# A change to a kernel

A Trainium2 kernel in raw Bass. Each change is traced through the code before it is run; then its result is given, and at the end why.

## The inputs

From the reference program:

~~~python
D_MODEL = 1024
BATCH = 1
SEQ = 512
DEPTH = 1
D_MIX = D_MODEL
D_GROUP = D_MIX // 4
HEAD_DIM = 64
N_HEADS = D_GROUP // HEAD_DIM
Q_BLOCK = 128
RWKV_LORA = 32
CONV_WIDTH = 4
LRU_C = 8.0
RMS_EPS = 1e-6
GN_EPS = 64e-5
N_RWKV_SHIFT = 3 * D_GROUP + 2 * RWKV_LORA
N_IN = 14 * D_GROUP + N_HEADS + 2 * RWKV_LORA
DEPTH_2 = 2
GRID_W = 64
CTX_LEN = 256
N_MIXERS = 4
GROUP_W = D_MODEL // N_MIXERS
MIX_W = N_MIXERS * GROUP_W
N_FOURIER = GROUP_W // HEAD_DIM
N_DIFF = GROUP_W // HEAD_DIM
DIFF_QK = HEAD_DIM // 2
DIFF_V = HEAD_DIM
N_NA = GROUP_W // HEAD_DIM
NA_KH_MAX = 8
NA_KW = 16
N_GMLP = GROUP_W // HEAD_DIM
CHUNK = 128
D_FF = 2816
CONV_W = 3
ROPE_BASE = 10000.0
EPS = 1e-6
IN_W = GROUP_W + 3 * GROUP_W + 3 * GROUP_W + 2 * GROUP_W
_drawn_inputs = setup_inputs
def setup_inputs(seed=0):
    out = dict(first_inputs(seed))
    for name, value in second_inputs(seed + 1).items():
        if name != "x":
            out[name + "_2"] = value
    return out
def setup_inputs(seed=0):
    import zlib
    import numpy as np
    out = dict(_drawn_inputs(seed))
    spreads = {}
    factors = {'rwkv_w2': 8.0,
     'rwkv_a0': 4.527,
     'rwkv_a2': 4.866,
     'rwkv_k_k': 4.205,
     'rwkv_k_a': 3.335,
     'rwkv_ln_g': 4.309,
     'rwkv_ln_b': 8.0,
     'lru_b_a': 8.0,
     'lru_b_x': 8.0,
     'g_mix_2': 8.0,
     'g_ffn_2': 6.663,
     'diff_qn_2': 8.0,
     'diff_kn_2': 8.0,
     'diff_lam_2': 8.0,
     'diff_subln_2': 64.0,
     'na_qn_2': 8.0,
     'na_kn_2': 8.0,
     'na_rpb_2': 64.0,
     'gmlp_norm_2': 8.0,
     'gmlp_b_2': 8.0,
     'ffn_conv_b_2': 7.089}
    for name, (base, spread) in spreads.items():
        noise = np.random.default_rng([zlib.crc32(name.encode()), seed]).standard_normal(out[name].shape)
        drawn = base * np.exp(spread * noise) if base else spread * noise
        out[name] = jnp.asarray(drawn.astype(out[name].dtype))
    for name, factor in factors.items():
        out[name] = (out[name] * factor).astype(out[name].dtype)
    return out
~~~

## The kernel

This version passes the check below. Parts that the changes do not touch are left out, as marked.

~~~python
from contextlib import ExitStack
import numpy as np
import concourse.bass as bass
from concourse import mybir
F32 = mybir.dt.float32
F32R = mybir.dt.float32r
ALU = mybir.AluOpType
ACT = mybir.ActivationFunctionType
AX = mybir.AxisListType.X
ds = bass.ds
P = 128
D = 1024
KD = D // P
S = 512
C = 256
NT = S // P
# ... lines 17 to 19 left out
H = 4
HD = 64
R = 32
FF = 2816
KF = FF // P
# ... lines 25 to 27 left out
PAD = 4
RING = 4
# ... lines 30 to 39 left out
CONST, CONST_FIRST = {}, {}
# ... lines 41 to 74 left out
        self.sem = ctx.enter_context(nc.semaphore(name))
        self.n = 0
        self.base = 0
    def up(self, instruction, by=1):
        instruction.then_inc(self.sem, by)
        self.n += by
        return self.n
def start_phase(K):
    for s in K.signals.values():
        s.base = s.n
def link(eng, signal, instruction):
    eng.wait_ge(signal.sem, signal.up(instruction))
def exp_and_log(act):
    act.preload_act_table_set("natural_log_exp_and_others")
def meet(K):
    goal = K.met.n + 4
    @K.block.tensor
    def _(e):
        e.drain().then_inc(K.met.sem, 1)
        e.wait_ge(K.met.sem, goal)
    @K.block.vector
    def _(e):
        e.drain().then_inc(K.met.sem, 1)
        e.wait_ge(K.met.sem, goal)
    @K.block.scalar
    def _(e):
        e.drain().then_inc(K.met.sem, 1)
        e.wait_ge(K.met.sem, goal)
    @K.block.gpsimd
    def _(e):
        e.drain().then_inc(K.met.sem, 1)
        e.wait_ge(K.met.sem, goal)
    K.met.n = goal
    start_phase(K)
def arena(K, ctx, name, shape, dtype=F32):
    K.serial += 1
    return ctx.enter_context(K.nc.sbuf_tensor(f"{name}_{K.serial}", shape, dtype))
def arena_pair(K, ctx, name, shape):
    return arena(K, ctx, name + "_high", shape, F32R), arena(K, ctx, name + "_low", shape, F32R)
def three_products(pe, out, lhs, rhs, first, last):
    (lh, ll), (rh, rl) = lhs, rhs
    pe.matmul(out, lh, rh, start=first, stop=False, skip_group_check=True)
    pe.matmul(out, lh, rl, start=False, stop=False, skip_group_check=True)
    return pe.matmul(out, ll, rh, start=False, stop=last, skip_group_check=True)
def const(K, name, rows=slice(0, P)):
# ... lines 120 to 124 left out
def prm(K, name, col=0, n=1, rows=slice(0, P)):
    a = PRM[name][0] + col
    return K.prm[rows, a:a + n]
def row(K, name, first=0, n=G):
    a = ROW[name][0] + first
    return K.rows_first[:, a:a + n] if a < ROWS_FIRST else K.rows[:, a - ROWS_FIRST:a - ROWS_FIRST + n]
def stream_weights(K, n_units):
    @K.block.sync
    def _(sp):
        for j in range(RING):
            sp.dma_start(K.ring[:, j], K.w_units[j]).then_inc(K.slot_full[j].sem, 16)
        with sp.Fori(0, n_units // RING - 1) as i:
            for j in range(RING):
                sp.wait_ge(K.unit_used.sem, i * RING + j + 1)
                sp.dma_start(K.ring[:, j], K.w_units[ds(i * RING + (j + RING), 1)]
                             .rearrange("u p n -> (u p) n")).then_inc(K.slot_full[j].sem, 16)
# ... lines 141 to 147 stand in the diff
    with ExitStack() as ctx:
        sq, rstd = room or (arena(K, ctx, "squares", [P, KD, S]),
                            arena(K, ctx, "rstd", [P, max(c0 + w for c0, w, _, _ in parts)]))
        @K.block.scalar
        def _(act):
            exp_and_log(act)
            for n, (c0, w, _, shift) in enumerate(parts):
                if n:
                    act.wait_ge(low_ready.sem, low_ready.base + n * KD)
# ... lines 157 to 159 left out
                link(act, K.act_step, act.activation(rstd[:, c0:c0 + w], K.ps[n][:, 0:w], ACT.Ln,
                                                     bias=K.eps[:, 0:1], scale=1.0 / D))
# ... lines 162 to 170 left out
        def _(pe):
            for n, (c0, w, _, _) in enumerate(parts):
                for k in range(KD):
                    pe.wait_ge(square.sem, square.base + n * KD + k + 1)
                    mm = pe.matmul(K.ps[n][:, 0:w], const(K, "ones"), sq[:, k, 0:w],
                                   start=(k == 0), stop=(k == KD - 1))
                stat.up(mm)
        @K.block.vector
        def _(dve):
            for n, (c0, w, gain, shift) in enumerate(parts):
# ... lines 181 to 185 left out
                for k in range(KD if split else 0):
                    dve.wait_ge(high_ready.sem, high_ready.base + n * KD + k + 1)
                    low, high = dst[1][:, k, c0:c0 + w], dst[0][:, k, c0:c0 + w].bitcast(F32)
                    if shift is None:
                        low_ready.up(dve.tensor_tensor(low, sq[:, k, 0:w], high, ALU.subtract))
# ... lines 191 to 199 stand in the diff
            high_ready.up(act.copy(dst[0][:, k, 0:w], src[:, k, 0:w]))
    @K.block.vector
# ... lines 202 to 209 stand in the diff
    if guard:
        act.wait_ge(K.unit_done.sem, i * RING + (K.unit_done.base + j - 1))
# ... lines 212 to 238 stand in the diff
            q = first + j
            pe.wait_ge(K.unit_used.sem, i * RING + (q + 1))
# ... lines 241 to 288 stand in the diff
    def _(pe):
        for j in range(units):
            q = first + j
            pe.wait_ge(K.unit_used.sem, q + 1)
            for m in range(tiles):
                for kk in range(2):
                    k, c = 2 * j + kk, slice(kk * S, kk * S + S)
                    mm = three_products(pe, K.ps[m][:, :], tuple(x[:, k, m * P:m * P + P] for x in moving),
                                        (K.w_high[:, q % 2, c], K.w_low[:, q % 2, c]), k == 0, k == KD - 1)
                if j == units - 1:
# ... lines 299 to 322 stand in the diff
    scored, max_ready, exped, weighted, turned_up, turned_out, mixed, put = (K.signals[n] for n in (
        "scored", "max_ready", "exped", "weighted", "turned_up", "turned_out", "mixed", "put"))
# ... lines 325 to 330 left out
    with ExitStack() as ctx:
# ... lines 332 to 337 left out
        def score_tile(t, c, a, b):
            first = slot * ((t * n_comp + c) % 2)
            return K.psum[:, first + a:first + b]
        @K.block.tensor
        def _(pe):
# ... lines 343 to 364 left out
            def mix(t):
# ... lines 366 to 368 left out
                tiles = items[t]["tiles"]
# ... lines 370 to 383 left out
        def _(dve):
            def maxima(t):
                kw, bias = items[t]["kw"], items[t]["bias"]
# ... lines 387 to 416 left out
            def output(t):
                dve.wait_ge(mixed.sem, mixed.base + t + 1)
                src = K.ps[out_bank + t % 2][:, 0:HD]
# ... lines 420 to 460 left out
    def _(pe):
        for u in range(2):
            for n, m in enumerate(tiles):
                mm = pe.transpose(K.ps[u][:, n * P:n * P + P], y[:, m, u * P:u * P + P], const(K, "ident"))
            turned_up.up(mm)
    @K.block.vector
    def _(dve):
        for u in range(2):
            dve.wait_ge(turned_up.sem, turned_up.base + u + 1)
            put_done.up(put(dve, u, K.ps[u][:, 0:len(tiles) * P]))
    meet(K)
def forgetting_attention(K, p, v, y):
    gates, = (K.signals[n] for n in ("prepared",))
    rows = slice(64, 64 + H)
    with ExitStack() as ctx:
# ... lines 476 to 479 left out
        def _(dve):
# ... lines 481 to 484 left out
            dve.wait_ge(K.signals["soft"].sem, K.signals["soft"].base + 1)
# ... lines 486 to 490 left out
        def _(act):
            exp_and_log(act)
            act.wait_ge(gates.sem, gates.base + 1)
            for func, scale, bias in ((ACT.Abs, 1.0, 0.0), (ACT.Exp, -1.0, 0.0)):
                link(act, K.act_step, act.activation(a[rows, :], a[rows, :], func, scale=scale))
            K.signals["soft"].up(act.activation(a[rows, :], a[rows, :], ACT.Ln, bias=K.one[rows, 0:1]))
# ... lines 497 to 619 left out
    conv, gated, rate_ready, done = (K.signals[n] for n in ("prepared", "scored", "exped", "weighted"))
# ... lines 621 to 629 left out
        def _(pool):
            K.loaded_late.up(pool.dma_start(w[:, :, :], K.lru_w_dram.rearrange("p (a b) -> p a b", a=4)), 16)
# ... lines 632 to 655 left out
        def _(pe):
            pe.wait_ge(K.loaded_late.sem, w_value)
            for i in range(2):
                pe.wait_ge(conv.sem, conv.base + i + 1)
                pe.matmul(K.ps[2 * i][:, :], w[:, i], xc[:, i], start=True, stop=True)
                gated.up(pe.matmul(K.ps[2 * i + 1][:, :], w[:, 2 + i], xc[:, i], start=True, stop=True))
# ... lines 662 to 685 left out
def rwkv(K, p, y):
    sig = K.signals
    with ExitStack() as ctx:
# ... lines 689 to 705 left out
        def _(pool):
            K.loaded_late.up(pool.dma_start(lora[:, :], K.lora_dram), 16)
        lora_value = K.loaded_late.n
        mixed, low_ready, projected, act_out, kk_out, normed = (sig[n] for n in (
            "prepared", "soft", "scored", "exped", "weighted", "summed"))
# ... lines 711 to 770 left out
        def _(pe):
            pe.wait_ge(K.loaded_late.sem, lora_value)
            pe.wait_ge(low_ready.sem, low_ready.base + 2)
# ... lines 774 to 778 left out
            pe.wait_ge(low_ready.sem, low_ready.base + 3)
# ... lines 780 to 800 left out
        def _(dve):
            for n in range(0, 8, 2):
                dve.wait_ge(turned_up.sem, turned_up.base + n + 1)
                ins = dve.tensor_copy(tok[n // 2][:, :, 0:P], K.ps[n % 6][:, :].rearrange("p (c f) -> p c f", c=NT))
                turned_out[0].up(ins)
        @K.block.scalar
        def _(act):
            for n in range(1, 8, 2):
                act.wait_ge(turned_up.sem, turned_up.base + n + 1)
                turned_out[1].up(act.copy(tok[n // 2][:, :, P:2 * P],
                                          K.ps[n % 6][:, :].rearrange("p (c f) -> p c f", c=NT)))
        meet(K)
        rwkv_chunks(K, kk, rate, k, r, a_tok, b_tok, k_tok, v_tok, decay_end, rkr, p, y)
def rwkv_chunks(K, ad, bd, kd, rd, a_tok, b_tok, k_tok, v_tok, decay_end, rkr, p, y):
    sig = K.signals
    produced, taken, x_ready, x_used, m_up, m_out, t_up, t_out, w_up, w_out, u_up, u_out, y_up, y_out, s_out = (
        sig[n] for n in ("produced", "taken", "x_ready", "x_used", "m_up", "m_out", "t_up", "t_out", "w_up",
                         "w_out", "u_up", "u_out", "y_up", "y_out", "s_out"))
    heads = [(e, i) for e in range(2) for i in range(2)]
    wide = lambda ap: ap.unsqueeze(1).to_broadcast([P, 2, P])
    with ExitStack() as ctx:
# ... lines 822 to 832 left out
        def _(pe):
            for c in range(NT):
                tc_ = slice(c * CH, c * CH + CH)
                if c:
                    pe.wait_ge(y_out.sem, y_out.base + c)
                    pe.wait_ge(s_out.sem, s_out.base + c + 1)
                else:
                    pe.wait_ge(s_out.sem, s_out.base + 1)
# ... lines 841 to 960 left out
        def _(act):
            for n in range(NT * (LEVELS - 1)):
                act.wait_ge(m_up.sem, m_up.base + n + 1)
                if n:
                    act.wait_ge(t_up.sem, t_up.base + n)
                m_out.up(act.copy(m_mat[:, :, :, :].rearrange("p e i t -> p (e i t)"), K.ps[6][:, :]))
# ... lines 967 to 992 left out
        def _(act):
            exp_and_log(act)
            act.wait_ge(centred.sem, centred.base + 1)
            squared.up(act.activation(sqh, yh, ACT.Square))
            act.wait_ge(centred.sem, centred.base + 2)
            link(act, K.act_step, act.activation(stats2[:, :], stats2[:, :], ACT.Ln, bias=K.gn_eps[:, 0:1],
                                                 scale=1.0 / HD))
            inv.up(act.activation(stats2[:, :], stats2[:, :], ACT.Exp, scale=-0.5))
        meet(K)
def modulation_units(K, pe, n):
    for _ in range(min(n, MOD_UNITS - K.units_modulated)):
        q, (g, j) = K.modulation_first + K.units_modulated, divmod(K.units_modulated, 4)
        at = 2 * (MOD_GROUPS - 1 - g)
        pe.wait_ge(K.slot_full[q % RING].sem, 16 * (q // RING + 1))
# ... lines 1007 to 1013 left out
def finish_modulation(K):
    rows, per_layer = 2 * MOD_GROUPS, MOD_GROUPS // 2
    summed, copied, turned_up = (K.signals[n] for n in ("summed", "prepared", "turned_up"))
    with ExitStack() as ctx:
        by_row = arena(K, ctx, "mods_by_row", [P, S])
        @K.block.tensor
        def _(pe):
            modulation_units(K, pe, MOD_UNITS)
            summed.up(pe.drain())
# ... lines 1023 to 1028 left out
        def _(dve):
# ... lines 1030 to 1032 left out
            bias = prm(K, "b_ada", 0, 2 * 6 * KD)
# ... lines 1034 to 1045 left out
        meet(K)
def modulated_norm(K, layer, which, with_ctx, h, room=None):
    def part(s, c0, w):
# ... lines 1049 to 1055 stand in the diff
                                  (DQ, "dqn", "block32", 32), (NQ, "nqn", "block64", 64)):
        for i in range(2):
            jobs.append((u + i, name, block, width, 0, S))
# ... lines 1059 to 1061 left out
    with ExitStack() as ctx:
# ... lines 1063 to 1066 left out
        def _(act):
# ... lines 1068 to 1072 left out
            def root(n):
# ... lines 1074 to 1077 left out
                link(act, K.act_step, act.activation(rs[:, n % 2, 0:w], K.ps[n % 2][:, 0:w], ACT.Ln,
                                                     bias=K.eps[:, 0:1], scale=1.0 / width))
# ... lines 1080 to 1087 left out
        def _(pe):
            for n, (u, _, block, _, c0, w) in enumerate(jobs):
                pe.wait_ge(squared.sem, squared.base + n + 1)
                if n >= 2:
                    pe.wait_ge(inv.sem, inv.base + n - 1)
                summed.up(pe.matmul(K.ps[n % 2][:, 0:w], const(K, block), sq[:, n % 2, 0:w],
                                    start=True, stop=True))
        @K.block.vector
        def _(dve):
            for n, (u, name, _, _, c0, w) in enumerate(jobs):
                dve.wait_ge(inv.sem, inv.base + n + 1)
                done.up(dve.scalar_tensor_tensor(p[:, u, c0:c0 + w], p[:, u, c0:c0 + w], prm(K, name, layer),
                                                 rs[:, n % 2, 0:w], ALU.mult, ALU.mult))
        meet(K)
        @K.block.tensor
        def _(pe):
            for n, u in enumerate((DK, DK + 1, DQ, DQ + 1)):
                summed.up(pe.matmul(K.ps[n][:, :], const(K, "rope_swap"), p[:, u, 0:S], start=True, stop=True))
        @K.block.vector
        def _(dve):
            for n, u in enumerate((DK, DK + 1, DQ, DQ + 1)):
                dve.wait_ge(summed.sem, summed.base + n + 1)
                dve.tensor_tensor(p[:, u, 0:S], p[:, u, 0:S], rope[:, 0], ALU.mult)
                link(dve, K.dve_step, dve.tensor_tensor(turned[:, n], K.ps[n][:, :], rope[:, 1], ALU.mult))
                dve.tensor_tensor(p[:, u, 0:S], p[:, u, 0:S], turned[:, n], ALU.add)
        meet(K)
def fourier(K, p, dft, parts):
    first_up, first_out, second_up, put = (K.signals[n] for n in ("scored", "exped", "mixed", "put"))
    jobs = [(i, c0, w) for c0, w in parts for i in range(2)]
    with ExitStack() as ctx:
# ... lines 1118 to 1145 left out
        half = lambda buf, n, q, w: buf[:, n % 2, q * w // P // 2:(q + 1) * w // P // 2, :]
        src = lambda q, w: K.psum[:, q * S:q * S + w].rearrange("p (t f) -> p t f", f=2 * P) if w == S \
            else K.psum[:, q * S:q * S + 2 * P].unsqueeze(1)
        def first(eng, q, op):
            for n, (i, c0, w) in enumerate(jobs):
                eng.wait_ge(first_up.sem, first_up.base + n + 1)
                if n >= 2:
                    eng.wait_ge(second_up.sem, second_up.base + n - 1)
# ... lines 1154 to 1164 left out
        def _(dve):
            first(dve, 0, dve.tensor_copy)
        @K.block.scalar
        def _(act):
            first(act, 1, act.copy)
# ... lines 1170 to 1177 left out
        def _(dve):
            link(dve, K.dve_step, dve.tensor_tensor(prod[:, :, :], l4[:, 0:4:2], l4[:, 1:4:2], ALU.mult))
            summed.up(dve.tensor_reduce(neg_lam[:, 0:2], prod[:, :, :], AX, ALU.add))
            dve.wait_ge(exped.sem, exped.base + 1)
            link(dve, K.dve_step, dve.tensor_tensor(neg_lam[:, 2:3], neg_lam[:, 1:2], neg_lam[:, 0:1], ALU.subtract))
            dve.tensor_scalar(neg_lam[:, 3:4], neg_lam[:, 2:3], -lambda_init(layer), None, ALU.add)
        @K.block.scalar
        def _(act):
            act.wait_ge(summed.sem, summed.base + 1)
            exped.up(act.activation(neg_lam[:, 0:2], neg_lam[:, 0:2], ACT.Exp))
# ... lines 1188 to 1203 left out
def neighbourhood_attention(K, layer, p, v, y, tiles, key_tiles, key0, bias):
    kw = len(key_tiles) * P
    items = []
    for h in range(H):
        r, i = slice(64 * (h % 2), 64 * (h % 2) + HD), h // 2
        for m in tiles:
            q = p[r, NQ + i, m * P:m * P + P]
            first = 7 - 2 * m
# ... lines 1212 to 1218 left out
def head_norm(K, src, gain, tiles, factor=1.0):
# ... lines 1220 to 1227 left out
        def _(act):
            exp_and_log(act)
            squared.up(act.activation(sq[:, :, :], src[:, m, :], ACT.Square))
            act.wait_ge(summed.sem, summed.base + 1)
            link(act, K.act_step, act.activation(st[:, :, :], st[:, :, :], ACT.Ln, bias=K.eps[:, 0:1],
                                                 scale=1.0 / HD))
            inv.up(act.activation(st[:, :, :], st[:, :, :], ACT.Exp, scale=-0.5))
# ... lines 1235 to 1252 left out
    def _(pe):
        for n, m in enumerate(tiles):
            for h in range(H):
                mm = pe.matmul(K.ps[n][:, h * HD:h * HD + HD], ws[:, h], uv[:, m, G + h * HD:G + h * HD + HD],
                               start=True, stop=True)
            mixed.up(mm)
    @K.block.vector
    def _(dve):
        for n, m in enumerate(tiles):
            dve.wait_ge(mixed.sem, mixed.base + n + 1)
            for h in range(H):
                c = slice(h * HD, h * HD + HD)
                ins = dve.scalar_tensor_tensor(y[:, m, c], K.ps[n][:, c], prm(K, "gmlp_b", layer * H + h),
                                               uv[:, m, c], ALU.add, ALU.mult)
    meet(K)
def feed_forward(K, layer, with_ctx):
    W = S + C if with_ctx else S
    conv, gate_done, emptied = K.signals["conv"], K.signals["silu"], K.signals["main_free"]
    ZW = S + C + 4
    spans = [(0, S, 1)] + ([(S, C, S + 3)] if with_ctx else [])
    first = K.unit
    wc = PRM["conv_w2"][0] + layer * 3 * 44
    bc = PRM["conv_b2"][0] + layer * 44
# ... lines 1276 to 1303 stand in the diff
            def empty(i, j):
                act.wait_ge(K.unit_done.sem, i * RING + (j + K.unit_done.base + 1))
                act.wait_ge(conv.sem, i * RING + (j + conv.base + 1))
# ... lines 1307 to 1309 left out
                if j % 2:
                    act.wait_ge(conv.sem, i * RING + (j + conv.base + RING))
                    act.activation(t[:, j - 1, 0:W], t[:, j - 1, 0:W], ACT.Silu).then_inc(gate_done.sem, 1)
            def unit(i, j):
# ... lines 1314 to 1322 stand in the diff
                tile = (j % 2) * KF + j // 2
                column = lambda c: K.prm[:, ds(i * 2 + (c + tile), 1)]
# ... lines 1325 to 1328 left out
                for tap in range(3):
                    if tap:
                        dve.wait_ge(K.conv_step.sem, i * STEPS + (K.conv_step.base + at + tap))
                    for s, (c0, w, z0) in enumerate(spans):
                        to, src = t[:, j, c0:c0 + w], z[:, j, z0 - 1 + tap:z0 - 1 + tap + w]
# ... lines 1334 to 1337 left out
                    ins.then_inc(conv.sem if tap == 2 else K.conv_step.sem, 1)
                if j % 2:
                    dve.wait_ge(conv.sem, i * RING + (j + conv.base + RING + 1))
# ... lines 1341 to 1343 left out
            def unit(i, j):
                split_low(K, dve, i, j + 1)
                convolve(i, j)
# ... lines 1347 to 1369 stand in the diff
        def _(pe):
            def unit(i, j, n=None):
                q = first + j
                n = j if n is None else n
                pe.wait_ge(K.unit_used.sem, i * RING + (q + 1))
                pe.wait_ge(low_ready.sem, i * RING + (low_ready.base + j + 1))
# ... lines 1376 to 1384 left out
                mm.then_inc(K.unit_done.sem, 1)
            for a in (0, half):
# ... lines 1387 to 1395 left out
                unit(0, a + 10)
        @K.block.scalar
# ... lines 1398 to 1407 stand in the diff
                        each(i, a + j, i * RING + j)
                for j in range(8, half):
                    each(0, a + j, j)
        @K.block.vector
# ... lines 1412 to 1423 stand in the diff
                    n = 4 * a + o
                    ins = dve.scalar_tensor_tensor(K.xT[:, n, 0:S], K.ps[o][:, :], K.mods[:, layer, 5 * KD + n, 0:1],
# ... lines 1426 to 1434 left out
            for a in (0, half):
                with dve.Fori(0, 2) as i:
                    for j in range(RING):
                        each(i, a + j, i * RING + j)
# ... lines 1439 to 1454 stand in the diff
        K = Kit()
        K.nc, K.serial, K.unit = nc, 0, 0
        K.probe = probe
        K.signals = {n: Signal(nc, ctx, n) for n in SIGNALS}
        K.met, K.unit_used, K.loaded_late = (K.signals[n] for n in ("met", "unit_used", "loaded_late"))
        K.unit_done, K.high_split = K.signals["unit_done"], K.signals["high_split"]
        K.act_step, K.dve_step, K.conv_step = (K.signals[n] for n in ("act_step", "dve_step", "conv_step"))
        K.slot_full = [Signal(nc, ctx, f"slot_full{j}") for j in range(RING)]
        K.w_units, K.lru_w_dram, K.lora_dram = dram["w_units"], dram["lru_w"], dram["lora"]
        sb = lambda name, shape: ctx.enter_context(nc.sbuf_tensor(name, shape, F32))
        K.psum = ctx.enter_context(nc.psum_tensor("psum", [P, 8 * S], F32))
        K.ps = [K.psum[:, j * S:(j + 1) * S] for j in range(8)]
        K.ring = sb("ring", [P, RING, KD * P])
        K.xT = sb("xT", [P, KD, S + C])
        K.w_high, K.w_low = arena_pair(K, ctx, "unit", [P, 2, KD * P])
        K.cst = sb("constants", [P, width(CONST)])
        K.prm = sb("parameters", [P, NPRM])
        K.rows = sb("row_parameters", [P, NROW - ROWS_FIRST])
        K.mods = sb("mods", [P, 2, 6 * KD, 2])
        K.gains = sb("gains", [P, 2, 2, 2, KD])
        scal = sb("scalars", [P, 8])
        K.eps, K.gn_eps, K.one, K.half, K.minus_half = (scal[:, j:j + 1] for j in range(5))
        first = ctx.enter_context(ExitStack())
        K.cst_first = arena(K, first, "constants_first", [P, width(CONST_FIRST)])
        K.rows_first = arena(K, first, "row_parameters_first", [P, ROWS_FIRST])
        K.cond = arena(K, first, "cond", [P, KD, 4 * MOD_GROUPS - 2])
        K.block = ctx.enter_context(nc.Block())
        loaded, K.loaded_rest = K.signals["loaded"], K.signals["loaded_rest"]
        @K.block.scalar
        def _(act):
# ... lines 1485 to 1492 left out
            act.wait_ge(loaded.sem, loaded.n)
        @K.block.gpsimd
        def _(pool):
            for at, value in ((K.eps, EPS), (K.gn_eps, GN_EPS), (K.one, 1.0), (K.half, HALF),
                              (K.minus_half, -HALF)):
                pool.memset(at, value)
            pool.memset(K.cond[:, :, :], 0.0)
        stream_weights(K, N_UNITS)
        @K.block.tensor
        def _(pe):
            pe.sem_inc(K.unit_done.sem, 1)
        K.unit_done.n = 1
# ... lines 1505 to 1509 left out
        def _(sp):
            sp.wait_ge(K.met.sem, K.met.n)
            sp.dma_start(dram["out"], K.xT[:, :, 0:S]).then_inc(K.signals["stored"].sem, 16)
            sp.wait_ge(K.signals["stored"].sem, 16)
def first_block(K):
    @K.block.scalar
    def _(act):
        act.activation(K.cond[:, :, 2 * MOD_GROUPS - 2:2 * MOD_GROUPS],
                       prm(K, "c", 0, 2 * KD).rearrange("p (s k) -> p k s", s=2), ACT.Silu)
    outer = ExitStack()
    with ExitStack() as ctx:
        K.yT = arena(K, outer, "yT", [P, KD, S])
        p = arena(K, ctx, "p", [P, N1F, PAD + S])
# ... lines 1523 to 1529 stand in the diff
        @K.block.scalar
# ... lines 1531 to 1538 stand in the diff
            K.probe("p", p[:, :, PAD:]); K.probe("v", v[:, :, :])
        @K.block.scalar
        def _(act):
            for u in range(GATE, GATE + 8):
                act.activation(p[:, u, PAD:], p[:, u, PAD:], ACT.Silu)
        meet(K)
        K.modulation_first, K.units_modulated = K.unit, 0
# ... lines 1546 to 1548 left out
        tiles = range(NT)
# ... lines 1550 to 1566 left out
    def add_to_x(dve, u, bank):
        x = at_unit(K.xT, u, 0, S)
# ... lines 1569 to 1576 stand in the diff
    if K.probe:
        K.probe("x2", K.xT[:, :, 0:S])
def at_unit(buf, u, a, b):
    if isinstance(u, int):
        return buf[:, u, a:b]
    return buf[:, ds(u, 1), a:b].rearrange("p a w -> p (a w)")
def second_block(K, dram):
    @K.block.vector
    def _(dve):
        dve.tensor_scalar(prm(K, "dqn", 0, 2), prm(K, "dqn", 0, 2), 32 ** -0.5, None, ALU.mult)
        dve.tensor_scalar(prm(K, "nqn", 0, 2), prm(K, "nqn", 0, 2), HD ** -0.5, None, ALU.mult)
# ... lines 1588 to 1590 left out
    for layer in range(2):
        ctx_out = layer == 0
        outer = ExitStack()
        K.yT = arena(K, outer, "yT", [P, KD, S + C])
# ... lines 1595 to 1597 left out
        def lat(dve, u, bank):
# ... lines 1599 to 1601 left out
        def cnt(act, u, bank):
            m = K.mods[:, layer, ds(u + 2 * KD, 1), 1:2].rearrange("p a b -> p (a b)")
# ... lines 1604 to 1613 stand in the diff
                    dve.tensor_tensor(K.xT[:, :, S:S + C], K.xT[:, :, S:S + C], K.ctx_gain[:, :, :], ALU.add)
                meet(K)
# ... lines 1616 to 1620 left out
def mixers(K, layer, ctx_out, dram):
    late, tables = K.loaded_late, K.signals["loaded_tables"]
    lat_tiles, ctx_tiles, all_tiles = range(NT), range(NT, MT), range(MT)
    with ExitStack() as ctx:
        p = arena(K, ctx, "p", [P, N2F, S + C])
        v = arena(K, ctx, "v", [P, MT, 4 * P])
        uv = arena(K, ctx, "uv", [P, MT, 4 * P])
# ... lines 1628 to 1638 stand in the diff
        inner.close()
        if K.probe:
            K.probe(f"p2_{layer}", p[:, :, 0:S])
        tiles = all_tiles if ctx_out else lat_tiles
        rope = arena(K, ctx, "rope", [P, 2, S])
        ws = arena(K, ctx, "gmlp_ws", [P, H, P])
        bias = arena(K, ctx, "bias", [P, H, 16, HD])
        with ExitStack() as inner:
            dft = arena(K, inner, "dft", [P, 2, NT, S])
# ... lines 1648 to 1656 stand in the diff
                act.activation(uv[:, 0:len(tiles), :], uv[:, 0:len(tiles), :], ACT.Gelu_apprx_tanh)
# ... lines 1658 to 1663 stand in the diff
                                       const(K, "window").unsqueeze(1).to_broadcast([P, 16, HD]), ALU.add)
            fourier(K, p, dft, [(0, S)] + ([(S, C)] if ctx_out else []))
# ... lines 1666 to 1687 left out
    return max(b for _, b in table.values())
def constant_tables():
    tables = [np.zeros((P, width(x)), np.float32) for x in (CONST, CONST_FIRST)]
# ... lines 1691 to 1693 left out
        tables[name not in CONST][:, a:b] = value
# ... lines 1695 to 1743 left out
def lay_out(a):
# ... lines 1745 to 1750 left out
    first = [cols(w1, at[n], g) for n in ("fq", "fk", "sq", "sk")]
# ... lines 1752 to 1754 left out
    first = np.concatenate(first, axis=1)
    units = [tile_units(first[:, :N1F * P]), token_units(first[:, N1F * P:])]
# ... lines 1757 to 1764 left out
        up = a["ffn_up_2"][l].reshape(D, 2, KF, P).transpose(0, 2, 1, 3).reshape(D, 2 * FF)
# ... lines 1766 to 1772 left out
    for name, src in (("norm_g", "norm_g"), ("w0", "rwkv_w0"), ("a0", "rwkv_a0"), ("k_k", "rwkv_k_k"),
                      ("k_a", "rwkv_k_a"), ("r_k", "rwkv_r_k"), ("conv_w", "lru_conv_w"), ("conv_b", "lru_conv_b"),
                      ("b_a", "lru_b_a"), ("b_x", "lru_b_x"), ("lam", "lru_lambda"), ("final_g", "final_g"),
                      ("g_mix", "g_mix_2"), ("g_ffn", "g_ffn_2"), ("b_ada", "b_ada_2"),
                      ("conv_w2", "ffn_conv_2"), ("conv_b2", "ffn_conv_b_2"), ("c", "c_2")):
# ... lines 1778 to 1781 left out
    for name, src, n in (("dqn", "diff_qn_2", 4), ("dkn", "diff_kn_2", 4), ("nqn", "na_qn_2", 2), ("nkn", "na_kn_2", 2)):
# ... lines 1783 to 1788 left out
    for n, src in enumerate(("lru_w_a", "lru_w_x")):
# ... lines 1790 to 1797 left out
    bias = np.zeros((2, HD, 2, H, 16, HD), np.float32)
# ... lines 1799 to 1814 left out
    dram = {n: nc.dram_tensor(f"in_{n}", v.shape, F32, kind="ExternalInput").ap() for n, v in arrays.items()}
# ... lines 1816 to 1820 left out
~~~

## The check

Each version is built for the chip and then run in the instruction-level simulator with its race detector on. The run must end, and the outputs must be finite and agree with the reference within bounds. A version can fail by a data race, a semaphore race, a deadlock, NaN or inf, wrong values, a read of memory that it has not written, or a refusal by the build. The simulator fills memory that was never written with NaN and refuses most reads of bytes that still belong to an earlier tile.

## Change 1, to the kernel above

~~~diff
--- before.py
+++ after.py
@@ -141,7 +141,7 @@
         for u in range(n_units - n_units % RING, n_units):
             sp.wait_ge(K.unit_used.sem, u - RING + 1)
             sp.dma_start(K.ring[:, u % RING], K.w_units[u]).then_inc(K.slot_full[u % RING].sem, 16)
-def rms_phase(K, src, dst, parts, room=None):
+def rms_phase(K, src, dst, parts, room=None, end=True):
     square, stat, rstd_ready, scaled, high_ready, low_ready = (K.signals[n] for n in (
         "square", "stat", "rstd", "normed", "high_ready", "low_ready"))
     split = isinstance(dst, tuple)
@@ -191,9 +191,10 @@
                     else:
                         low_ready.up(dve.scalar_tensor_tensor(low, sq[:, k, 0:w], shift(k), high,
                                                               ALU.add, ALU.subtract))
-        meet(K)
-def split_phase(K, src, dst, w):
-    high_ready = K.signals["high_ready"]
+        if end:
+            meet(K)
+def split_moving(K, src, dst, w):
+    high_ready, low_ready = K.signals["high_ready"], K.signals["low_ready"]
     @K.block.scalar
     def _(act):
         for k in range(KD):
@@ -202,8 +203,8 @@
     def _(dve):
         for k in range(KD):
             dve.wait_ge(high_ready.sem, high_ready.base + k + 1)
-            dve.tensor_tensor(dst[1][:, k, 0:w], src[:, k, 0:w], dst[0][:, k, 0:w].bitcast(F32), ALU.subtract)
-    meet(K)
+            low_ready.up(dve.tensor_tensor(dst[1][:, k, 0:w], src[:, k, 0:w], dst[0][:, k, 0:w].bitcast(F32),
+                                           ALU.subtract))
 def split_high(K, act, i, j, guard=True):
     q = K.unit + j
     act.wait_ge(K.slot_full[q % RING].sem, i * 16 + 16 * (q // RING + 1))
@@ -212,27 +213,51 @@
     act.copy(K.w_high[:, q % 2], K.ring[:, q % RING]).then_inc(K.high_split.sem, 1)
 def split_low(K, dve, i, j):
     q = K.unit + j
-    dve.wait_ge(K.high_split.sem, i * RING + (K.high_split.base + j + 1))
+    dve.wait_ge(K.high_split.sem, i * RING + (K.high_split.n + j))
     dve.tensor_tensor(K.w_low[:, q % 2], K.ring[:, q % RING], K.w_high[:, q % 2].bitcast(F32),
                       ALU.subtract).then_inc(K.unit_used.sem, 1)
+def split_first(K):
+    @K.block.scalar
+    def _(act):
+        split_high(K, act, 0, 0, guard=False)
+    K.high_split.n += 1
+    @K.block.vector
+    def _(dve):
+        split_low(K, dve, 0, 0)
+    K.unit_used.n += 1
+def used_units(K, count, more):
+    K.unit_used.n += count - 1 + more
+    K.high_split.n += count - 1 + more
+    K.unit_done.n += count
+    K.unit += count
 def weights(K, q, k):
     c = slice(k * P, k * P + P)
     return K.w_high[:, q % 2, c], K.w_low[:, q % 2, c]
 def in_turns(eng, count, body):
     turns, rest = divmod(count, RING)
-    if turns == 1:
+    if turns:
         for j in range(RING):
             body(0, j)
-    elif turns:
-        with eng.Fori(0, turns) as i:
+    if turns == 2:
+        for j in range(RING):
+            body(1, j)
+    elif turns > 2:
+        with eng.Fori(1, turns) as i:
             for j in range(RING):
                 body(i, j)
     for j in range(rest):
         body(turns, j)
-def project(K, count, with_ctx, evac_main, evac_ctx, moving):
+def feature_unit(K, pe, q, j, moving, with_ctx, waits):
+    for s, (bank, a, b) in enumerate(((j, 0, S), (4 + j, S, S + C))[:1 + with_ctx]):
+        for k in range(KD):
+            if waits:
+                pe.wait_ge(K.signals["low_ready"].sem, waits[s] + k + 1)
+            mm = three_products(pe, K.ps[bank][:, 0:b - a], weights(K, q, k), tuple(m[:, k, a:b] for m in moving),
+                                k == 0, k == KD - 1)
+    mm.then_inc(K.unit_done.sem, 1)
+def project(K, count, with_ctx, evac_main, evac_ctx, moving, waits=None):
     main_free, ctx_free = K.signals["main_free"], K.signals["ctx_free"]
     first = K.unit
-    part = lambda k, a, b: tuple(m[:, k, a:b] for m in moving)
     @K.block.tensor
     def _(pe):
         def unit(i, j):
@@ -241,48 +266,32 @@
             pe.wait_ge(main_free.sem, i * RING + (j + main_free.base + 1))
             if with_ctx:
                 pe.wait_ge(ctx_free.sem, i * RING + (j + ctx_free.base + 1))
-            for k in range(KD):
-                mm = three_products(pe, K.ps[j][:, :], weights(K, q, k), part(k, 0, S), k == 0, k == KD - 1)
-                if with_ctx:
-                    mm = three_products(pe, K.ps[4 + j][:, 0:C], weights(K, q, k), part(k, S, S + C),
-                                        k == 0, k == KD - 1)
-            mm.then_inc(K.unit_done.sem, 1)
+            feature_unit(K, pe, q, j, moving, with_ctx, waits if isinstance(i, int) and i == j == 0 else None)
         in_turns(pe, count, unit)
     @K.block.vector
     def _(dve):
-        def empty(i, j):
+        def unit(i, j):
+            split_low(K, dve, i, j + 1)
             dve.wait_ge(K.unit_done.sem, i * RING + (j + K.unit_done.base + 1))
             evac_main(dve, i * RING + j, K.ps[j]).then_inc(main_free.sem, 1)
-        def unit(i, j):
-            split_low(K, dve, i, j + 1)
-            empty(i, j)
         dve.sem_inc(main_free.sem, RING)
-        split_low(K, dve, 0, 0)
-        in_turns(dve, count - 1, unit)
-        empty(*divmod(count - 1, RING))
+        in_turns(dve, count, unit)
     @K.block.scalar
     def _(act):
-        def empty(i, j):
+        def unit(i, j):
+            split_high(K, act, i, j + 1)
             if with_ctx:
                 act.wait_ge(K.unit_done.sem, i * RING + (j + K.unit_done.base + 1))
                 evac_ctx(act, i * RING + j, K.ps[4 + j]).then_inc(ctx_free.sem, 1)
-        def unit(i, j):
-            split_high(K, act, i, j + 1)
-            empty(i, j)
         if with_ctx:
             act.sem_inc(ctx_free.sem, RING)
-        split_high(K, act, 0, 0, guard=False)
-        in_turns(act, count - 1, unit)
-        empty(*divmod(count - 1, RING))
+        in_turns(act, count, unit)
     if with_ctx:
         ctx_free.n += RING + count
     main_free.n += RING + count
-    K.unit_used.n += count
-    K.unit_done.n += count
-    K.high_split.n += count
-    K.unit += count
+    used_units(K, count, True)
     meet(K)
-def project_tokens(K, buf, tiles, moving):
+def project_tokens(K, buf, tiles, moving, more=True):
     tile_done = K.signals["tile_done"]
     first, units = K.unit, 4
     @K.block.tensor
@@ -299,24 +308,22 @@
                     tile_done.up(mm)
             if j < units - 1:
                 mm.then_inc(K.unit_done.sem, 1)
-        pe.sem_inc(K.unit_done.sem, 1)
+        pe.drain().then_inc(K.unit_done.sem, 1)
     @K.block.vector
     def _(dve):
-        for j in range(units):
+        for j in range(1, units + more):
             split_low(K, dve, 0, j)
         for m in range(min(NT, tiles)):
             dve.wait_ge(tile_done.sem, tile_done.base + m + 1)
             dve.tensor_copy(buf[:, m, :], K.ps[m][:, :])
     @K.block.scalar
     def _(act):
-        for j in range(units):
-            split_high(K, act, 0, j, guard=j > 0)
+        for j in range(1, units + more):
+            split_high(K, act, 0, j)
         for m in range(NT, tiles):
             act.wait_ge(tile_done.sem, tile_done.base + m + 1)
             act.copy(buf[:, m, :], K.ps[m][:, :])
-    for s in (K.unit_used, K.unit_done, K.high_split):
-        s.n += units
-    K.unit += units
+    used_units(K, units, more)
     meet(K)
 def softmax_attention(K, items, scale, neg_lam=None, beside=None):
     n_comp = len(items[0]["scores"])
@@ -1049,7 +1056,9 @@
         shift = 3 * KD * which
         return (c0, w, lambda k: K.gains[:, layer, which, s, k:k + 1],
                 lambda k: K.mods[:, layer, shift + k, s:s + 1])
-    rms_phase(K, K.xT, h, [part(0, 0, S)] + ([part(1, S, C)] if with_ctx else []), room)
+    base = K.signals["low_ready"].n
+    rms_phase(K, K.xT, h, [part(0, 0, S)] + ([part(1, S, C)] if with_ctx else []), room, end=False)
+    return base, base + KD
 def query_key_norms(K, layer, p, with_ctx_q, rope):
     jobs = []
     for u, name, block, width in ((DK, "dkn", "block32", 32), (NK, "nkn", "block64", 64),
@@ -1276,28 +1285,22 @@
     TURNS = 2 * KF // RING
     with ExitStack() as ctx:
         h = arena_pair(K, ctx, "h", [P, KD, S + C])
-        modulated_norm(K, layer, 1, with_ctx, h)
         hid = arena(K, ctx, "hidden", [P, KF, S + C])
         inner = ctx.enter_context(ExitStack())
         z = arena(K, inner, "z", [P, 4, ZW])
         t = arena(K, inner, "conv_out", [P, 4, S + C])
+        padded = K.signals["padded"]
         @K.block.gpsimd
         def _(pool):
-            pool.memset(z[:, :, :], 0.0)
-        meet(K)
+            padded.up(pool.memset(z[:, :, :], 0.0))
+        waits = modulated_norm(K, layer, 1, with_ctx, h, (hid[:, 0:KD, 0:S], hid[:, KD, :]))
         @K.block.tensor
         def _(pe):
             def unit(i, j):
                 q = first + j
                 pe.wait_ge(K.unit_used.sem, i * RING + (q + 1))
                 pe.wait_ge(emptied.sem, i * RING + (j + emptied.base + 1))
-                for k in range(KD):
-                    mm = three_products(pe, K.ps[j][:, :], weights(K, q, k), (h[0][:, k, 0:S], h[1][:, k, 0:S]),
-                                        k == 0, k == KD - 1)
-                    if with_ctx:
-                        mm = three_products(pe, K.ps[4 + j][:, 0:C], weights(K, q, k),
-                                            (h[0][:, k, S:S + C], h[1][:, k, S:S + C]), k == 0, k == KD - 1)
-                mm.then_inc(K.unit_done.sem, 1)
+                feature_unit(K, pe, q, j, h, with_ctx, waits if isinstance(i, int) and i == j == 0 else None)
             in_turns(pe, 2 * KF, unit)
         @K.block.scalar
         def _(act):
@@ -1314,9 +1317,8 @@
                 split_high(K, act, i, j + 1)
                 empty(i, j)
             act.sem_inc(emptied.sem, RING)
-            split_high(K, act, 0, 0, guard=False)
-            in_turns(act, 2 * KF - 1, unit)
-            empty(*divmod(2 * KF - 1, RING))
+            act.wait_ge(padded.sem, padded.n)
+            in_turns(act, 2 * KF, unit)
         @K.block.vector
         def _(dve):
             def convolve(i, j):
@@ -1347,23 +1349,19 @@
             STEPS = 10
             dve.sem_inc(conv.sem, RING)
             dve.sem_inc(K.conv_step.sem, 1)
-            split_low(K, dve, 0, 0)
-            in_turns(dve, 2 * KF - 1, unit)
-            convolve(*divmod(2 * KF - 1, RING))
+            in_turns(dve, 2 * KF, unit)
         K.conv_step.n += TURNS * 10 + 1
         conv.n += RING + 2 * KF
         gate_done.n += KF
         emptied.n += RING + 2 * KF
-        for s in (K.unit_used, K.unit_done, K.high_split):
-            s.n += 2 * KF
-        K.unit += 2 * KF
+        used_units(K, 2 * KF, True)
         meet(K)
         inner.close()
         if K.probe:
             K.probe(f"hid{layer}", hid[:, :, 0:S])
         put, ctx_put, high_ready, low_ready = (K.signals[n] for n in ("put", "ctx_put", "high_ready", "low_ready"))
         mv = arena_pair(K, ctx, "hidden_part", [P, 2, 2, S + C])
-        first, half = K.unit, KF // 2
+        first, half, more = K.unit, KF // 2, layer == 0
         def hidden(n):
             return hid[:, ds(n * 2, 2), 0:W]
         @K.block.tensor
@@ -1398,10 +1396,10 @@
         def _(act):
             def each(i, j, n):
                 q = first + j
-                act.wait_ge(K.slot_full[q % RING].sem, i * 16 + 16 * (q // RING + 1))
                 act.wait_ge(K.unit_done.sem, i * RING + (K.unit_done.base + j - 1))
-                act.copy(K.w_high[:, q % 2], K.ring[:, q % RING]).then_inc(K.high_split.sem, 1)
                 act.copy(mv[0][:, q % 2, :, 0:W], hidden(n)).then_inc(high_ready.sem, 1)
+                if more or j + 1 < KF:
+                    split_high(K, act, i, j + 1)
             for a in (0, half):
                 with act.Fori(0, 2) as i:
                     for j in range(RING):
@@ -1412,12 +1410,11 @@
         def _(dve):
             def each(i, j, n):
                 q = first + j
-                dve.wait_ge(K.high_split.sem, i * RING + (K.high_split.base + j + 1))
-                dve.tensor_tensor(K.w_low[:, q % 2], K.ring[:, q % RING], K.w_high[:, q % 2].bitcast(F32),
-                                  ALU.subtract).then_inc(K.unit_used.sem, 1)
                 dve.wait_ge(high_ready.sem, i * RING + (high_ready.base + j + 1))
                 dve.tensor_tensor(mv[1][:, q % 2, :, 0:W], hidden(n), mv[0][:, q % 2, :, 0:W].bitcast(F32),
                                   ALU.subtract).then_inc(low_ready.sem, 1)
+                if more or j + 1 < KF:
+                    split_low(K, dve, i, j + 1)
             def add(a):
                 dve.wait_ge(K.unit_done.sem, K.unit_done.base + half * (a + 1))
                 for o in range(4):
@@ -1439,16 +1436,16 @@
                 for j in range(8, half):
                     each(0, a + j, j)
                 add(a // half)
-        for s in (K.unit_used, K.unit_done, K.high_split, high_ready, low_ready):
-            s.n += KF
-        K.unit += KF
+        high_ready.n += KF
+        low_ready.n += KF
+        used_units(K, KF, more)
         meet(K)
 SIGNALS = ("met", "act_step", "dve_step", "conv_step", "unit_used", "loaded_late", "unit_done", "high_split",
            "high_ready", "low_ready", "square", "stat", "rstd", "normed", "main_free", "ctx_free",
            "scored", "max_ready", "exped", "weighted", "turned_up", "turned_out", "mixed", "put",
            "ctx_put", "prepared", "soft", "summed", "produced", "taken", "x_ready", "x_used",
            "m_up", "m_out", "t_up", "t_out", "w_up", "w_out", "u_up", "u_out", "y_up", "y_out",
-           "s_out", "tile_done", "conv", "silu", "pair_done", "loaded", "loaded_tables", "loaded_rest", "stored")
+           "s_out", "tile_done", "conv", "silu", "pair_done", "loaded", "padded", "loaded_tables", "loaded_rest", "stored")
 N_UNITS = N1F + N1T + KD + MOD_UNITS + 2 * (N2F + 8 + KD + 44 + 22)
 def build(nc, dram, probe=None):
     with ExitStack() as ctx:
@@ -1523,7 +1520,8 @@
         v = arena(K, ctx, "v", [P, NT, 2 * G])
         inner = ctx.enter_context(ExitStack())
         h = arena_pair(K, inner, "h", [P, KD, S])
-        rms_phase(K, K.xT, h, [(0, S, lambda k: prm(K, "norm_g", k), None)], (K.yT, v[:, 0, :]))
+        split_first(K)
+        rms_phase(K, K.xT, h, [(0, S, lambda k: prm(K, "norm_g", k), None)], (K.yT, v[:, 0, :]), end=False)
         @K.block.gpsimd
         def _(pool):
             pool.memset(p[:, :, 0:PAD], 0.0)
@@ -1531,8 +1529,9 @@
         def _(act):
             act.wait_ge(K.loaded_rest.sem, K.loaded_rest.n)
         project(K, N1F, False,
-                lambda dve, u, bank: dve.tensor_copy(at_unit(p, u, PAD, PAD + S), bank[:, :]), None, h)
-        project_tokens(K, v, NT, h)
+                lambda dve, u, bank: dve.tensor_copy(at_unit(p, u, PAD, PAD + S), bank[:, :]), None, h,
+                (K.signals["low_ready"].base,))
+        project_tokens(K, v, NT, h, more=False)
         inner.close()
         y = arena(K, ctx, "y", [P, NT, G])
         if K.probe:
@@ -1569,8 +1568,9 @@
         return dve.tensor_tensor(x, x, bank[:, :], ALU.add)
     with outer, ExitStack() as ctx:
         parts = arena_pair(K, ctx, "y", [P, KD, S])
-        split_phase(K, K.yT, parts, S)
-        project(K, KD, False, add_to_x, None, parts)
+        split_first(K)
+        split_moving(K, K.yT, parts, S)
+        project(K, KD, False, add_to_x, None, parts, (K.signals["low_ready"].base,))
     if K.probe:
         K.probe("x1", K.xT[:, :, 0:S])
     rms_phase(K, K.xT, K.xT, [(0, S, lambda k: prm(K, "final_g", k), None)])
@@ -1604,10 +1604,10 @@
             return act.activation(at_unit(K.ctx_gain, u, 0, C), bank[:, 0:C], ACT.Identity, scale=m)
         with outer, ExitStack() as ctx:
             parts = arena_pair(K, ctx, "y", [P, KD, S + C])
-            split_phase(K, K.yT, parts, S + C if ctx_out else S)
+            split_moving(K, K.yT, parts, S + C if ctx_out else S)
             if ctx_out:
                 K.ctx_gain = arena(K, ctx, "ctx_gain", [P, KD, C])
-            project(K, KD, ctx_out, lat, cnt, parts)
+            project(K, KD, ctx_out, lat, cnt, parts, (K.signals["low_ready"].base,) * 2)
             if ctx_out:
                 @K.block.vector
                 def _(dve):
@@ -1628,11 +1628,11 @@
         y = arena(K, ctx, "y", [P, MT, G])
         inner = ctx.enter_context(ExitStack())
         h = arena_pair(K, inner, "h", [P, KD, S + C])
-        modulated_norm(K, layer, 0, True, h, (K.yT[:, :, 0:S], y[:, 0:3, :].rearrange("p m f -> p (m f)")))
+        waits = modulated_norm(K, layer, 0, True, h, (K.yT[:, :, 0:S], y[:, 0:3, :].rearrange("p m f -> p (m f)")))
         def feature(first):
             return (lambda dve, u, bank: dve.tensor_copy(at_unit(p, u + first, 0, S), bank[:, :]),
                     lambda act, u, bank: act.copy(at_unit(p, u + first, S, S + C), bank[:, 0:C]))
-        project(K, 4, True, *feature(0), h)
+        project(K, 4, True, *feature(0), h, waits)
         project(K, 6, ctx_out, *feature(4), h)
         project_tokens(K, v, MT, h)
         project_tokens(K, uv, MT if ctx_out else NT, h)
@@ -1648,9 +1648,6 @@
             @K.block.gpsimd
             def _(pool):
                 late.up(pool.dma_start(dft[:, :, :, :], dram["dft"]), 16)
-                for table, src in ((ws[:, :, :], dram["gmlp_ws"][:, layer]), (rope[:, :, :], dram["rope"]),
-                                   (bias[:, :, :, :], dram["na_bias"][:, layer])):
-                    tables.up(pool.dma_start(table, src), 16)
                 pool.wait_ge(late.sem, late.n)
             @K.block.scalar
             def _(act):
@@ -1658,6 +1655,9 @@
             meet(K)
             @K.block.gpsimd
             def _(pool):
+                for table, src in ((ws[:, :, :], dram["gmlp_ws"][:, layer]), (rope[:, :, :], dram["rope"]),
+                                   (bias[:, :, :, :], dram["na_bias"][:, layer])):
+                    tables.up(pool.dma_start(table, src), 16)
                 pool.wait_ge(tables.sem, tables.n)
                 for h in range(H):
                     pool.tensor_tensor(bias[:, h], bias[:, h],
~~~

### Trace

1. Diff, in order.
- `rms_phase`: gains `end`, making its closing `meet` optional.
- `split_phase` becomes `split_moving`: `low_ready` increments, no `meet`.
- `split_low`: waits on `high_split.n + j`, not base. New `split_first` and `used_units`.
- `in_turns`: first turn unrolled, the loop starts at 1. New `feature_unit` (banks `j`, `4 + j`).
- `project` and `project_tokens`: split unit j+1, one ahead; in `project_tokens` a drain carries the last `unit_done`.
- `modulated_norm`: returns `low_ready` thresholds.
- `feed_forward`: norm scratch inside `hid`, `z` memset under `padded`, down phase splits one ahead.
- `first_block`, `second_block`, `mixers`: callers; three table DMAs move behind a `meet`.

2. Split numbering. `split_first` raises `high_split.n` from 0 to 1, then `split_low(K, dve, 0, 0)` waits for 1 + 0 = 1, which is the copy just issued. `project` with q = K.unit + j + 1 waits n + j + 1: for j = 0 that is 2, the second copy. After count units `used_units` adds count - 1 + 1, so n stays one ahead of the consumed units. `project_tokens` runs j = 1..4 with `more`, four splits, and adds 4; with `more=False` three splits, adds 3. After `more=False` the next projection is preceded by `split_first`. The down phase on layer 1 makes 21 splits and adds 21. The counts agree.

3. Is every first unit split by somebody? The N1F projection has `split_first`; its last trip splits the first token unit. The modulation units follow with nothing presplit, and the output projection has its own `split_first`. Its last trip splits the first unit of layer 0. From there projection, tokens, output projection, up and down each hand one on, and layer 0 down has `more` true. `w_high` and `w_low` are allocated in the outer context, so the handed-on unit survives. The modulation's advance of `K.unit` is in lines left out; its ring order is unchanged.

4. Could a split overwrite weights still in use? The guard is `unit_done.base + j - 1` plus i * RING. For j+1 = 1 it asks base + 0; for j+1 = 2 it asks base + 1, so unit 0, the same parity, is done. A middle trip i = 1, j+1 = 3 asks base + 6, and unit 5 is the sixth. In tokens, unit 4 asks base + 3, so unit 2 is done. The last increment sits on `pe.drain()`, which the Trainium skill's PSUM page states waits for the engine to go idle. The low half is ordered by `high_split`.

5. `in_turns`. KD = 8: turns 2, bodies (0, j) and (1, j). Count 6: one turn and two of rest with i = 1. Count 44: first turn unrolled, then `Fori(1, 11)`, no rest. `unit` covers j = 0..43, so the removed trailing `empty` and `convolve` calls are included. Integer i was already accepted in the old remainder trips.

6. Without the meet after the norm, does PE read `h` early? Unit 0 waits `waits[s] + k + 1` before each k. `low_ready.up` follows the subtract, which itself waits `high_ready`, so both halves are written. For the context part the base is base + KD, and part 1 produces base + 9..base + 16. Later units follow unit 0 on PE. `base = K.signals["low_ready"].n` equals the phase base, as the preceding phase ended in a meet. For `split_moving` both spans use the same base, since one copy covers all columns.

7. PSUM. The norm's sums use banks 0 and 1, read by ACT's `Ln`. Unit 0 writes bank 0 only after the first `low_ready`, which depends on rstd and therefore on that read. Bank 1 is written by unit 1, after unit 0 has waited for all of part 1; where part 1 is absent bank 1 holds no sums. Bank 4 has no reader in the norm. Closed.

8. Can the queues block each other? PE issues both sum groups before the projection. ACT's part 1 waits for part 0's lows on DVE, which need only part 0's sums. DVE reaches `split_low` of unit 1 after its lows, ACT reaches `split_high` of unit 1 after its highs, with the guard at base. PE's unit 0 needs a split already made. No cycle appears.

9. Scratch in `hid`. `hid[:, 0:KD, 0:S]` is 8 by 512 and `hid[:, KD, :]` has 768 columns, enough for c0 + w = 768. Does the gate output overwrite squares still needed? The printed gate waits are on DVE, after its own last low, and that low followed PE's sums and ACT's copies. Scratch is written by the norm before it is read. The old separate squares array is gone, so space does not grow.

10. `z`. Pool zeroes it after the previous meet, and ACT executes `act.wait_ge(padded.sem, padded.n)` (1, then 2) before its first evacuation. DVE sees `z` only through ACT's evacuation signal, so the pad columns are ordered too. `padded` is in `SIGNALS`.

11. Down phase. The old order made split 11 follow `add(0)`; now `split_low` for unit 11 precedes it. Does that let PE overwrite the banks being added? PE also waits `low_ready.base + j + 1` = base + 12, and that low is issued by DVE in trip 11, after `add(0)`. `add(0)` itself waits 11 units, none needing unit 11. PE's own extra waits are in lines left out.

12. Tables. Pool issues three DMAs after the meet, waits for the full `tables.n`, then edits `bias`. The use of `rope` and `ws` stands in lines left out after `fourier`; the pool wait stood after that meet before as well, so any consumer's ordering rests on the same later point.

13. Weighing. The riskiest new access is PE's unit 0 reading `h` and writing bank 0 while the norm runs; `pe.wait_ge(K.signals["low_ready"].sem, waits[s] + k + 1)` closes it. No fault was found in the printed lines; the forecast is a pass.

Verdict before the run: it passes the check (chance of passing: 82 in 100).

### Result

The version passed the check.

## Why change 1 passed

A near version failed with a semaphore race:

~~~text
SemaphoreRace: PE (I-4923) increments semaphore 106:unit_done from 51 to 52 and is not ordered after Activation (I-4955)'s wait for it >= 51, which can be met by PE (I-4885) (incremented it to 51) and also by this update: on hardware the wait may pass after either.
~~~

From that version to this one:

~~~diff
--- before.py
+++ after.py
@@ -309,5 +309,5 @@
             if j < units - 1:
                 mm.then_inc(K.unit_done.sem, 1)
-        pe.sem_inc(K.unit_done.sem, 1)
+        pe.drain().then_inc(K.unit_done.sem, 1)
     @K.block.vector
     def _(dve):
~~~

The weakest place is `project_tokens`. ACT now splits units 1 to 4 when `more` is true, and `split_high` guards unit 4 with `unit_done` >= base + 3, the count at which unit 2 has finished with that half of `w_high`. Three matmuls raise the count to base + 3; a fourth increment closes the phase. `pe.drain().then_inc(K.unit_done.sem, 1)` keeps that fourth one behind the matmuls: the Trainium skill's PSUM page says a drain waits for the engine to go idle, while an increment by a sequencer instruction can fire with matmuls in flight.

The near version had `pe.sem_inc(K.unit_done.sem, 1)`. Its message fits base 48: I-4885 is likely unit 2's last matmul (51), I-4923 the `sem_inc` (52), I-4955 unit 4's guard (>= 51). The rule, from the message: a wait must not be one that a different increment, ordered neither after the wait nor after the increments it counts, can also meet.

The kernel before the change kept `sem_inc` safely. Its last guard was unit 3's, base + 2, and PE passed `pe.wait_ge(K.unit_used.sem, q + 1)` for unit 3 only after that split, so after that wait. PE waits for no unit 4 in the phase. On a chip (not run) the early count would let ACT overwrite weights that unit 2 may still read.

The trace in hindsight. Step 4 decided it: the token guard of base + 3 for unit 4, and the drain that carries the last increment. It closed the line without asking what a plain `sem_inc` would do there, and step 13 named another access, unit 0 of a projection reading `h` during the norm, as the riskiest. Steps 3, 11 and 12 rested partly on left-out lines, as did the `z` and gate orderings of steps 9 and 10. The pass settles for the simulator the early reads behind `low_ready`, the scratch in `hid`, and the order of `add(0)` against PE; it does not settle them for a chip.

To carry over. When a producer starts splitting one unit further ahead, find whether the consumer still waits for that unit within the phase; if not, check that a trailing increment of the guard's semaphore sits on an instruction that waits for the matmuls, such as a drain.
